# A change to a kernel

A Trainium2 kernel in raw Bass. Each change is traced through the code before it is run; then its result is given, and at the end why.

## The inputs

From the reference program:

~~~python
D_MODEL = 1024
BATCH = 1
SEQ = 1024
DEPTH = 1
DEC_BATCH = 8
DEC_SEQ = 16
PAST_LEN = 256
CHUNK = 64
MIX_WIDTH = D_MODEL
POOL_WIDTH = MIX_WIDTH // 2
POOL_GROUPS = 4
POOL_GROUP_DIM = POOL_WIDTH // POOL_GROUPS
POOL_WINDOWS = (2, 4, 8, 16)
POOL_HIST = max(POOL_WINDOWS) - 1
GMLP_WIDTH = MIX_WIDTH - POOL_WIDTH
GMLP_HEADS = 4
GMLP_HEAD_DIM = GMLP_WIDTH // GMLP_HEADS
GMLP_CHUNK = 128
PEER_HEADS = 8
PEER_NKEYS = 128
PEER_EXPERTS = PEER_NKEYS * PEER_NKEYS
PEER_TOPK = 16
PEER_DKEY = 256
PEER_DHALF = PEER_DKEY // 2
PEER_BLOCK = 256
N_MOD = 6
EPS = 1e-6
kernel_name = "hybrid_pool_gmlp_peer_stream_step"
_drawn_inputs = setup_inputs
def setup_inputs(seed: int = 0) -> dict:
    key = jax.random.key(seed)
    ks = jax.random.split(key, 24)
    f32 = jnp.float32
    nrm = lambda k, shape, s: (jax.random.normal(k, shape, f32) * s).astype(f32)
    D = D_MODEL
    return {
        "x_prompt": nrm(ks[0], (BATCH, SEQ, D), 1.0),
        "x_sample": nrm(ks[1], (DEC_BATCH, DEC_SEQ, D), 1.0),
        "cache_pool": nrm(ks[2], (DEPTH, DEC_BATCH, POOL_HIST, POOL_WIDTH), 1.0),
        "c_prompt": nrm(ks[3], (BATCH, D), 1.0),
        "c_sample": nrm(ks[4], (DEC_BATCH, D), 1.0),
        "w_ada": nrm(ks[5], (DEPTH, D, N_MOD * D), 0.5 * D ** -0.5),
        "b_ada": nrm(ks[6], (DEPTH, N_MOD * D), 0.01),
        "g_norm1": 1.0 + nrm(ks[7], (DEPTH, D), 0.02),
        "w_in": nrm(ks[8], (DEPTH, D, POOL_WIDTH + 2 * GMLP_WIDTH), D ** -0.5),
        "pool_w": nrm(ks[9], (DEPTH, POOL_GROUPS, POOL_GROUP_DIM, POOL_GROUP_DIM), POOL_GROUP_DIM ** -0.5),
        "pool_scale": 1.0 + nrm(ks[10], (DEPTH, POOL_WIDTH), 0.02),
        "gmlp_norm_g": 1.0 + nrm(ks[11], (DEPTH, GMLP_WIDTH), 0.02),
        "gmlp_ws": nrm(ks[12], (DEPTH, GMLP_HEADS, GMLP_CHUNK, GMLP_CHUNK), GMLP_CHUNK ** -0.5),
        "gmlp_bs": nrm(ks[13], (DEPTH, GMLP_HEADS, GMLP_CHUNK), 0.02),
        "w_out": nrm(ks[14], (DEPTH, MIX_WIDTH, D), MIX_WIDTH ** -0.5),
        "g_norm2": 1.0 + nrm(ks[15], (DEPTH, D), 0.02),
        "peer_wq": nrm(ks[16], (DEPTH, D, PEER_HEADS * PEER_DKEY), D ** -0.5),
        "peer_keys": nrm(ks[17], (DEPTH, PEER_HEADS, 2, PEER_NKEYS, PEER_DHALF), PEER_DHALF ** -0.5),
        "peer_u": nrm(ks[18], (DEPTH, PEER_EXPERTS, D), D ** -0.5),
        "peer_v": nrm(ks[19], (DEPTH, PEER_EXPERTS, D), PEER_HEADS ** -0.5),
        "g_final": 1.0 + nrm(ks[20], (D,), 0.02),
    }
def setup_inputs(seed=0):
    import zlib
    import numpy as np
    out = dict(_drawn_inputs(seed))
    spreads = {}
    factors = {'b_ada': 4.083,
     'g_norm1': 2.884,
     'pool_scale': 8.0,
     'gmlp_norm_g': 7.663,
     'gmlp_bs': 22.408,
     'g_norm2': 24.644,
     'g_final': 8.916}
    for name, (base, spread) in spreads.items():
        noise = np.random.default_rng([zlib.crc32(name.encode()), seed]).standard_normal(out[name].shape)
        drawn = base * np.exp(spread * noise) if base else spread * noise
        out[name] = __import__('jax').numpy.asarray(drawn.astype(out[name].dtype))
    for name, factor in factors.items():
        out[name] = (out[name] * factor).astype(out[name].dtype)
    return out
~~~

## The kernel

This version passes the check below. Parts that the changes do not touch are left out, as marked.

~~~python
import concourse.bass as bass
from concourse import mybir
from contextlib import ExitStack
F32 = mybir.dt.float32
F32R = mybir.dt.float32r
BF16 = mybir.dt.bfloat16
U32 = mybir.dt.uint32
ALU = mybir.AluOpType
ACT = mybir.ActivationFunctionType
AX = mybir.AxisListType
P = 128
D = 1024
KD = D // P
HALF = 512
PROMPT_TILES = 8
TILES = 9
PICKED = 4
DENSE = TILES - PICKED
STREAMS, STEP = 8, 16
HIST = 15
ZW = 1536
GROUPS = 4
HEADS = 8
TOPK = 16
NKEYS = 128
BLOCK = 64
BLOCKS = DENSE * P // BLOCK
BATCH = 8
NEG = -3.0e38
EPS = 1e-6
MODS = 6
SHIFT1, SCALE1, GATE1, SHIFT2, SCALE2, GATE2 = range(MODS)
SHARED = KD * ZW
# ... lines 34 to 36 left out
        self.eng, self.sem, self.base, self.n = eng, sem, 0, 0
    def loop(self, base):
        self.base, self.n = base, 0
# ... lines 40 to 47 left out
def sems(nc, stage, names):
    made = {n: nc.alloc_semaphore(name=f"{stage}_{n}") for n in names.split()}
    return type("Sems", (), made)
def input_weights(shared):
    return shared[:, :].rearrange("p (k n) -> p k n", k=KD)
def query_weights(shared, b):
# ... lines 54 to 62 stand in the diff
def sbuf(nc, ctx, name, shape, dtype=F32):
    return ctx.enter_context(nc.sbuf_tensor(name, shape, dtype))
def psum(nc, ctx, name, shape, dtype=F32):
    return ctx.enter_context(nc.psum_tensor(name, shape, dtype))
def modulation(nc, ctx, c_prompt, c_sample, w_ada, b_ada, g1, g2, ident_in, w_in, shared, mod_rows):
    S = sems(nc, "mod", "c_in ident bias norm_g silu cT_ps cT w0 w1 w2 rows_ps rows scaled stored w_in")
# ... lines 69 to 71 left out
    with ExitStack() as mem:
# ... lines 73 to 75 left out
        ident = sbuf(nc, mem, "ident_a", [P, P])
# ... lines 77 to 79 left out
        rows = sbuf(nc, mem, "mod_rows_sb", [NC, MODS, D])
# ... lines 81 to 86 left out
        def _(sp):
# ... lines 88 to 149 left out
        self.half = j + offset // 2
        self.s = offset % 2
        known = isinstance(j, int)
        self.first = known and self.n == 0
        self.last = self.sample = known and self.n == TILES - 1
# ... lines 155 to 159 left out
    S = sems(nc, "mix", "passed consts early mods_in mods_sample w_out_in x0 x1 r0 r1 ws_ps ws_sb wm bs_rep zero "
                             "sumsq mean rstd h_scaled h hT_ps hT z_ps zp zu zv v_squared v_summed vmean vrstd "
                             "v_scaled vn diff diffT pool pool_mixed gmlp_ps s_biased gmlp_mixed mix mix_read "
                             "x1_ready sumsq2 mean2 rstd2 h2_scaled h2 h2T_ps h2T x1_out0 x1_out1 h2_out h2T_out outs wq")
# ... lines 164 to 169 left out
        ident = sbuf(nc, mem, "ident_b", [P, P])
# ... lines 171 to 183 left out
        sumsq = sbuf(nc, mem, "sumsq", [P, 1])
        mean = sbuf(nc, mem, "mean", [P, 1])
        rstd = sbuf(nc, mem, "rstd", [P, 1])
# ... lines 187 to 192 left out
        uT = sbuf(nc, mem, "uT", [P, GROUPS, P])
# ... lines 194 to 588 left out
def routing(nc, ctx, wq, keys, u_table, v_table, ident_in, shared, h2_rows, h2T_tiles, gate_blocks, picks):
    S = sems(nc, "route", "passed consts wq experts_in iota h2 keys_ps keysT q_ps q qT_ps qT scores "
                               "scores_used shifted exp gate_ready keyed slotsT_ps slotsT left_hot left "
                               "right_hot right place_ps placed out0 out1 dve expert picked row_in used "
                               "u0 u1 u2 u3 u4 u5 u6 u7")
# ... lines 594 to 596 left out
    SUMS = NW + NARROW * 4
    with ExitStack() as mem:
# ... lines 599 to 601 left out
        ident = sbuf(nc, mem, "ident_c", [P, P])
# ... lines 603 to 611 left out
        pair = sbuf(nc, mem, "pair", [P, HEADS, TOPK])
# ... lines 613 to 633 left out
        stored = [S.out0, S.out1]
        ids, idsT, gatesT, acts = picks
        fetched = dense[0][:, :, :].rearrange("p (n i) j -> p n (i j)", n=8)
        token_row = dense[1][:, 0:D // BLOCK, :].rearrange("p i j -> p (i j)")
        row_loaded = [S.u0, S.u1, S.u2, S.u3, S.u4, S.u5, S.u6, S.u7]
        SLOTS = HEADS * TOPK
        BATCHES = P // BATCH
# ... lines 641 to 659 left out
        def _(sp):
# ... lines 661 to 670 left out
            def store(d):
                for half in range(2):
                    sp.wait_ge(S.placed, d * 32 + 2 + 16 * (half + 1))
                    sp.dma_start(gate_blocks[bass.ds(d * 2 + half, 1), :, :, :].rearrange("a p i j -> p (a i j)"),
                                 dense[half][:, :, :].rearrange("p i j -> p (i j)")).then_inc(stored[half], 16)
            for t in range(1, TILES - 1):
                load_h2(t)
            store(0)
# ... lines 679 to 686 stand in the diff
            for d in range(2, DENSE):
                store(d)
            sp.wait_ge(S.experts_in, (3 + DENSE) * 16)
            for half in range(2):
                sp.wait_ge(stored[half], DENSE * 16)
        @block.gpsimd
        def _(pool):
            pool.iota(iota_rank[:, :, :], pattern=[[1, TOPK], [0, TOPK]], base=0, channel_multiplier=0,
                      allow_small_or_imprecise_dtypes=True).then_inc(S.iota, 1)
            pool.iota(iota_keys[:, :, :], pattern=[[1, NKEYS], [0, BATCH]], base=0, channel_multiplier=0,
                      allow_small_or_imprecise_dtypes=True).then_inc(S.iota, 1)
            def fetch(slot):
                if slot >= 8:
                    pool.wait_ge(S.used, slot - 7)
                pool.indirect_dma_start(
                    out=fetched[:, slot % 8, :], out_offset=None, in_=u_table,
                    in_offset=bass.IndirectOffsetOnAxis(ap=ids[:, 0, slot:slot + 1], axis=0))\
# ... lines 704 to 723 left out
        def _(act):
# ... lines 725 to 788 left out
        def _(dve):
# ... lines 790 to 897 left out
            def expert_ids(t):
                dve.wait_ge(S.keyed, t + 1)
                nc.vector.scalar_tensor_tensor(out=slots[:, 0, :, :], in0=slots[:, 0, :, :], scalar=float(NKEYS),
                                               in1=slots[:, 1, :, :], op0=ALU.mult, op1=ALU.add).then_inc(S.expert, 1)
                dve.wait_ge(S.expert, t + 1)
                nc.vector.tensor_copy(ids[:, t, :], slots[:, 0, :, :].rearrange("p h k -> p (h k)"))\
                    .then_inc(S.picked, 1)
            def use(slot):
# ... lines 906 to 912 stand in the diff
                own.then(nc.vector.reciprocal(total[:, :], total[:, :]))
                nc.vector.tensor_tensor(slots[:, 2, :, :], soft[:, :, :],
                                        total[:, :].rearrange("p (h o) -> p h o", o=1)
                                        .to_broadcast([P, HEADS, TOPK]), ALU.mult).then_inc(S.gate_ready, 1)
# ... lines 917 to 953 left out
        def _(pe):
# ... lines 955 to 1029 left out
                product(0, b, range(2, KD))
                if b:
                    scores(0, b - 1)
# ... lines 1033 to 1044 stand in the diff
    TOKENS = DENSE * P
    GROUPS_A = 2
    GROUP = TOKENS // GROUPS_A
    OUTPUTS = 2 * DENSE
# ... lines 1049 to 1073 stand in the diff
        sumsq = sbuf(nc, mem, "sumsq_d", [P, TILES])
# ... lines 1075 to 1163 stand in the diff
                if n + 4 < TILES:
                    sp.wait_ge(S.summed, n + 1)
                    load_x1(n + 4)
                if n >= 2:
                    sp.wait_ge(S.final, n - 1)
                    store(FINAL[n - 2])
            for n in (TILES - 2, TILES - 1):
                sp.wait_ge(S.final, n + 1)
                store(FINAL[n])
            sp.wait_ge(S.stored, TILES * 16)
# ... lines 1174 to 1212 stand in the diff
            for n in range(TILES + 1):
                if n < TILES:
                    t = FINAL[n]
                    if t >= PICKED:
                        pool.wait_ge(S.y_free, RING + (PAIRS - 1) * OUTPUTS + (t - PICKED) * 2 + 2)
                    elif t == PICKED - 1:
                        pool.wait_ge(S.sums, PICKED * 2)
# ... lines 1220 to 1227 left out
        def _(act):
            def split_h(t):
                nc.scalar.activation(h_hi[:, :, t * P:(t + 1) * P], h_raw[t].rearrange("p (k t) -> p k t", k=KD),
                                     ACT.Copy).then_inc(S.h_hi, 1)
            def uT(e, s):
                act.wait_ge(S.uT_ps, e + 2)
                wait(act, S.act_ps, e * GROUPS_A - GROUPS_A)
# ... lines 1235 to 1277 stand in the diff
                    .then_inc(S.uT_hi, 1)
            for t in range(DENSE):
                split_h(t)
            pairs(act, pair)
            take_sums(PICKED - 1)
# ... lines 1283 to 1289 left out
        def _(dve):
            dve.sem_inc(S.y_free, RING)
            def uT(e, s):
                for n in range(2):
                    dve.wait_ge(S.uT_hi, e * 2 + n + 1)
                    part = slice(n * 4, n * 4 + 4)
                    nc.vector.tensor_tensor(uT_lo[s][:, part, :], uT_ps[:, part, :], uT_hi[s][:, part, :].bitcast(F32),
# ... lines 1297 to 1377 stand in the diff
                pair(c)
            def add_x1(n):
                t = FINAL[n]
                dve.wait_ge(S.weighted, n + 1)
                dve.wait_ge((S.x1_0, S.x1_1, S.x1_2, S.x1_3)[n % 4], n // 4 * 16 + 16)
                nc.vector.tensor_tensor(total(t), total(t), x1[n % 4], ALU.add).then_inc(S.summed, 1)
# ... lines 1384 to 1387 left out
            def normed(n):
# ... lines 1389 to 1392 left out
                nc.vector.scalar_tensor_tensor(out=total(t), in0=total(t), scalar=rstd[:, n:n + 1], in1=g_last,
                                               op0=ALU.mult, op1=ALU.mult).then_inc(S.final, 1)
            def finish(n):
                if 1 <= n <= TILES:
                    add_x1(n - 1)
                if 2 <= n <= TILES + 1:
# ... lines 1399 to 1474 stand in the diff
        mod_rows = nc.dram_tensor("mod_rows", (1 + STREAMS, MODS, D), F32, kind="Internal").ap()
        x1_rows = nc.dram_tensor("x1_rows", (TILES, P, D), F32, kind="Internal").ap()
        h2T_tiles = nc.dram_tensor("h2T_tiles", (TILES, P, D), F32, kind="Internal").ap()
        h2_rows = nc.dram_tensor("h2_rows", (TILES, P, D), F32, kind="Internal").ap()
        sums_rows = nc.dram_tensor("sums_rows", (PICKED, P, D), F32, kind="Internal").ap()
        gate_blocks = nc.dram_tensor("gate_blocks", (BLOCKS, P, NKEYS, BLOCK), F32, kind="Internal").ap()
        shared = ctx.enter_context(nc.sbuf_tensor("shared", [P, SHARED], F32))
        with nc.cleanup_on_exit():
            modulation(nc, ctx, a["c_prompt"], a["c_sample"], a["w_ada"][0], a["b_ada"][0], a["g_norm1"][0],
                       a["g_norm2"][0], a["identity"], a["w_in"][0], shared, mod_rows)
            mixing(nc, ctx, a["x_prompt"], a["x_sample"], a["cache_pool"], a["pool_w"][0],
                   a["pool_scale"][0], a["gmlp_norm_g"][0], a["gmlp_ws"][0], a["gmlp_bs"][0], a["w_out"][0],
# ... lines 1487 to 1493 stand in the diff
                h2_rows, sums_rows, gate_blocks, picks, y_prompt, y_sample)
_INS = ['x_prompt', 'x_sample', 'cache_pool', 'c_prompt', 'c_sample', 'w_ada', 'b_ada', 'g_norm1', 'w_in', 'pool_w',
        'pool_scale', 'gmlp_norm_g', 'gmlp_ws', 'gmlp_bs', 'w_out', 'g_norm2', 'peer_wq', 'peer_keys', 'peer_u',
# ... lines 1497 to 1532 left out
~~~

## The check

Each version is built for the chip and then run in the instruction-level simulator with its race detector on. The run must end, and the outputs must be finite and agree with the reference within bounds. A version can fail by a data race, a semaphore race, a deadlock, NaN or inf, wrong values, a read of memory that it has not written, or a refusal by the build. The simulator fills memory that was never written with NaN and refuses most reads of bytes that still belong to an earlier tile.

## Change 1, to the kernel above

~~~diff
--- before.py
+++ after.py
@@ -54,9 +54,9 @@
     return shared[:, b * KD * HALF:(b + 1) * KD * HALF].rearrange("p (k n) -> p k n", k=KD)
 def expert_memory(shared):
     ff = shared[:, 0:DENSE * D].rearrange("p (t d) -> p t d", t=DENSE)
-    u0, u1, v = (shared[:, (DENSE + n) * D:(DENSE + n + 1) * D] for n in range(3))
+    u0, u1, row = (shared[:, (DENSE + n) * D:(DENSE + n + 1) * D] for n in range(3))
     rows = [shared[:, (DENSE + 3 + n) * D:(DENSE + 4 + n) * D] for n in range(4)]
-    return ff, [u0, u1], v, rows
+    return ff, [u0, u1], row, rows
 def wait(eng, sem, value):
     if not isinstance(value, int) or value > 0:
         eng.wait_ge(sem, value)
@@ -679,8 +679,8 @@
             load_h2(TILES - 1)
             store(1)
             sp.wait_ge(S.q_ps, TILES * 4)
-            ff, u, v, rows = expert_memory(shared)
-            for dst, src in ((u[0], u_table[0:P, :]), (u[1], u_table[P:2 * P, :]), (v, v_table[0:P, :])):
+            ff, u, row, rows = expert_memory(shared)
+            for dst, src in ((u[0], u_table[0:P, :]), (u[1], u_table[P:2 * P, :]), (row, h2_rows[1, :, :])):
                 sp.dma_start(dst, src).then_inc(S.experts_in, 16)
             for d in range(DENSE):
                 sp.dma_start(ff[:, d, :], h2T_tiles[PICKED + d, :, :]).then_inc(S.experts_in, 16)
@@ -906,7 +906,7 @@
                 dve.wait_ge(row_loaded[slot % 8], slot // 8 * 16 + 16)
                 nc.vector.tensor_tensor_reduce(out=fetched[:, slot % 8, :], in0=fetched[:, slot % 8, :], in1=token_row,
                                                scale=1.0, scalar=0.0, op0=ALU.mult, op1=ALU.add,
-                                               accum_out=acts[:, 0, slot:slot + 1]).then_inc(S.used, 1)
+                                               accum_out=acts[:, slot:slot + 1]).then_inc(S.used, 1)
             def softmax(t):
                 dve.wait_ge(S.exp, t + 1)
                 own.then(nc.vector.tensor_reduce(total[:, :], soft[:, :, :], AX.X, ALU.add))
@@ -1033,12 +1033,19 @@
             turn(0, 3)
             scores(0, 3)
             periods(pe, period)
+def whole_and_rest(nc, mem, name, width):
+    names = [[f"{name}_{{}}{j}{s}" for s in range(2)] for j in range(2)]
+    with ExitStack() as again:
+        whole = [[sbuf(nc, again, n.format("all"), [P, width])[:, :] for n in row] for row in names]
+    rest = [[sbuf(nc, mem, n.format("lo"), [P, width], F32R)[:, :] for n in row] for row in names]
+    return whole, rest
 def experts(nc, ctx, u_table, v_table, g_final, ident_in, shared, mod_rows, x1_rows, h2_rows, sums_rows, gate_blocks,
             picks, y_prompt, y_sample):
-    S = sems(nc, "exp", "passed consts zero h_hi h_lo u0 u1 gates vld uT_ps uT_hi uT_lo act_ps gelu "
-                             "m m_hi m_lo v_hi v_lo y_ps y_free g_last gate2_0 gate2_1 x1_0 x1_1 x1_2 x1_3 weighted summed "
-                             "sumsq mean rstd final stored eye_in eye row_in row0 row1 row2 row3 used kept quad0 quad1 "
-                             "turned slot_act mT spread mixed sums sums_out sums0 sums1 sums2")
+    S = sems(nc, "exp", "passed consts zero h_hi h_lo u0 u1 gates0 gates1 v00 v01 v10 v11 uT_ps uT_hi uT_lo act_ps gelu "
+                             "m m_hi m_lo v_hi0 v_hi1 v_lo0 v_lo1 y_ps y_free g_last gate2_0 gate2_1 "
+                             "x1_0 x1_1 x1_2 x1_3 weighted summed "
+                             "sumsq mean rstd final stored column row_in row0 row1 row2 row3 used quad0 quad1 "
+                             "turned slot_act mT spread0 spread1 mixed0 mixed1 sums sums_out sums0 sums1 sums2")
     EXPERTS = NKEYS * NKEYS
     EB = EXPERTS // P
     PAIRS = EB // 2
@@ -1049,25 +1056,22 @@
     RING = 2
     SEGMENT = PAIRS // PICKED
     PER_PAIR = P // SEGMENT
+    DOTS = (PICKED - 1) * P
     with ExitStack() as mem:
-        ff, u, v, rows = expert_memory(shared)
+        ff, u, token_row, rows = expert_memory(shared)
         ids, idsT, gatesT, acts = picks
         ident = sbuf(nc, mem, "ident_d", [P, P])
         h_hi = sbuf(nc, mem, "h_hi", [P, KD, TOKENS], F32R)
         h_lo = sbuf(nc, mem, "h_lo", [P, KD, TOKENS], F32R)
         uT_hi = [sbuf(nc, mem, f"uT_hi{s}", [P, KD, P], F32R) for s in range(2)]
         uT_lo = [sbuf(nc, mem, f"uT_lo{s}", [P, KD, P], F32R) for s in range(2)]
-        gates = sbuf(nc, mem, "gates", [P, BLOCKS, 2, BLOCK])
-        g = sbuf(nc, mem, "g", [P, TOKENS])
-        m_hi = [sbuf(nc, mem, f"m_hi{s}", [P, TOKENS], F32R) for s in range(3)]
-        m_lo = [sbuf(nc, mem, f"m_lo{s}", [P, TOKENS], F32R) for s in range(3)]
-        v_hi = [sbuf(nc, mem, f"v_hi{s}", [P, D], F32R) for s in range(3)]
-        v_lo = [sbuf(nc, mem, f"v_lo{s}", [P, D], F32R) for s in range(3)]
-        token_row = sbuf(nc, mem, "token_row", [P, D])
-        quads = [[sbuf(nc, mem, f"quad{g}{q}", [P, D]) for q in range(4)] for g in range(2)]
-        sums = sbuf(nc, mem, "sums", [P, D])
-        eye = sbuf(nc, mem, "eye", [P, 32, 32], BF16)
-        slot_act = sbuf(nc, mem, "slot_act", [P, P])
+        gates = [sbuf(nc, mem, f"gates{s}", [P, BLOCKS, 2, BLOCK]) for s in range(2)]
+        m_hi = [[sbuf(nc, mem, f"m_hi{j}{s}", [P, TOKENS], F32R)[:, :] for s in range(2)] for j in range(2)]
+        v_hi = [[sbuf(nc, mem, f"v_hi{j}{s}", [P, D], F32R)[:, :] for s in range(2)] for j in range(2)]
+        m_all, m_lo = whole_and_rest(nc, mem, "m", TOKENS)
+        v_all, v_lo = whole_and_rest(nc, mem, "v", D)
+        quads = [[sbuf(nc, mem, f"quad{g}{q}", [P, D])[:, :] for q in range(4)] for g in range(2)]
+        column = sbuf(nc, mem, "column", [P, 32])
         mT = sbuf(nc, mem, "mT", [P, P])
         spread = sbuf(nc, mem, "spread", [P, 2, 4, 32])
         power = sbuf(nc, mem, "power_d", [P, 1])
@@ -1075,89 +1079,98 @@
         mean = sbuf(nc, mem, "mean_d", [P, TILES])
         rstd = sbuf(nc, mem, "rstd_d", [P, TILES])
         h_raw = [ff[:, t, :] for t in range(DENSE)]
+        sums = quads[1][0]
         x1 = [u[0], u[1], rows[0], rows[1]]
         g_last = rows[2]
-        gate2 = [v, rows[3]]
+        gate2 = [token_row, rows[3]]
         squares = uT_hi[1][:, :, :].rearrange("p k t -> p (k t)")
         FINAL = [*range(PICKED - 1), *range(PICKED, TILES), PICKED - 1]
         def total(t):
             if t >= PICKED:
                 return ff[:, t - PICKED, :]
-            return sums[:, :] if t == PICKED - 1 else quads[0][t][:, :]
+            return sums if t == PICKED - 1 else quads[0][t]
+        u_loaded = [S.u0, S.u1]
+        v_loaded = [[S.v00, S.v01], [S.v10, S.v11]]
+        gates_loaded = [S.gates0, S.gates1]
         sums_in = [S.sums0, S.sums1, S.sums2]
         row_loaded = [S.row0, S.row1, S.row2, S.row3]
         quad_loaded = [S.quad0, S.quad1]
+        v_hi_done, v_lo_done = [S.v_hi0, S.v_hi1], [S.v_lo0, S.v_lo1]
+        spread_done = [S.spread0, S.spread1]
+        mixed = [S.mixed0, S.mixed1]
         uT_ps = psum(nc, mem, "uT_ps", [P, KD, P])
         a_ps = [psum(nc, mem, f"a_ps{n}", [P, HALF]) for n in range(GROUPS_A)]
         y_ps = [psum(nc, mem, f"y_ps{n}", [P, HALF]) for n in range(RING)]
         picked_ps = [psum(nc, mem, f"picked_ps{n}", [P, HALF]) for n in range(2)]
         block = mem.enter_context(nc.Block())
-        def buffer(j, parity):
-            return 2 if j else parity
         def pairs(eng, pair):
             for s in range(PICKED):
-                pair(s * SEGMENT, 0, opens=s)
-                with eng.Fori(0, SEGMENT // 2 - 1) as i:
-                    pair(i * 2 + (s * SEGMENT + 1), 1)
-                    pair(i * 2 + (s * SEGMENT + 2), 0)
-                pair(s * SEGMENT + SEGMENT - 1, 1)
+                pair(s * SEGMENT, 0, s * SEGMENT // 2, opens=s)
+                looped = SEGMENT // 2 - 1 - int(s == PICKED - 1)
+                with eng.Fori(0, looped) as i:
+                    pair(i * 2 + (s * SEGMENT + 1), 1, i + s * SEGMENT // 2)
+                    pair(i * 2 + (s * SEGMENT + 2), 0, i + (s * SEGMENT // 2 + 1))
+                for c in range(looped * 2 + 1, SEGMENT):
+                    pair(s * SEGMENT + c, c % 2, (s * SEGMENT + c) // 2)
         @block.sync
         def _(sp):
-            for loaded in (S.u0, S.u1, S.vld):
+            for loaded in (S.u0, S.u1, S.row_in):
                 sp.sem_inc(loaded, 16)
             sp.dma_start(ident[:, :], ident_in).then_inc(S.consts, 16)
-            sp.dma_start(sums[:, :].rearrange("p (c k) -> p c k", c=32),
-                         ident_in[0:32, 0:32].partition_broadcast(P)).then_inc(S.eye_in, 16)
-            sp.dma_start(token_row[:, :], h2_rows[1, :, :]).then_inc(S.row_in, 16)
-            u_loaded = [S.u0, S.u1]
             def load_u(e, s):
                 wait(sp, S.uT_ps, e)
                 sp.dma_start(u[s], u_table[bass.ds(e * P, P), :]).then_inc(u_loaded[s], 16)
-            def load_v(e):
-                wait(sp, S.v_lo, e)
-                sp.dma_start(v, v_table[bass.ds(e * P, P), :]).then_inc(S.vld, 16)
-            def load_gates(c):
-                wait(sp, S.m, c * 2 * GROUPS_A)
-                sp.dma_start(gates[:, :, :, :],
+            def load_v(c, parity, j):
+                sp.dma_start(v_all[j][parity], v_table[bass.ds((c * 2 + j) * P, P), :])\
+                    .then_inc(v_loaded[j][parity], 16)
+            def load_gates(c, parity):
+                sp.dma_start(gates[parity][:, :, :, :],
                              gate_blocks[:, :, bass.ds(c * 2, 2), :].rearrange("n p i j -> p n (i j)"))\
-                    .then_inc(S.gates, 16)
+                    .then_inc(gates_loaded[parity], 16)
             def store(t):
                 if t < PROMPT_TILES:
                     dst = y_prompt[0, t * P:(t + 1) * P, :]
                 else:
                     dst = y_sample.rearrange("b t d -> (b t) d")
                 sp.dma_start(dst, total(t)).then_inc(S.stored, 16)
-            def pair(c, parity, opens=None):
+            def pair(c, parity, half, opens=None):
                 last = isinstance(c, int) and c == PAIRS - 1
-                if not (isinstance(c, int) and c == 0):
-                    load_u(c * 2 + 1, 1)
-                    load_v(c * 2)
                 if opens is not None and 1 <= opens < PICKED - 1:
                     sp.wait_ge(S.used, opens * P)
-                    sp.dma_start(token_row[:, :], h2_rows[opens + 1, :, :]).then_inc(S.row_in, 16)
+                    sp.dma_start(token_row, h2_rows[opens + 1, :, :]).then_inc(S.row_in, 16)
                 if not last:
-                    load_u(c * 2 + 2, 0)
-                load_v(c * 2 + 1)
+                    load_u(c * 2 + 3, 1)
                 if opens:
                     sp.wait_ge(S.sums, opens * 2)
-                    sp.dma_start(sums_rows[opens - 1, :, :], sums[:, :]).then_inc(S.sums_out, 16)
+                    sp.dma_start(sums_rows[opens - 1, :, :], sums).then_inc(S.sums_out, 16)
                 if not last:
-                    load_gates(c + 1)
-            load_gates(0)
+                    wait(sp, S.m, c * 2 * GROUPS_A)
+                    load_gates(c + 1, 1 - parity)
+                if not (isinstance(c, int) and c >= PAIRS - 2):
+                    load_u(c * 2 + 4, 0)
+                if not last:
+                    wait(sp, S.y_ps, c * OUTPUTS)
+                    for j in range(2):
+                        load_v(c + 1, 1 - parity, j)
+            for j in range(2):
+                load_v(0, 0, j)
+            load_gates(0, 0)
+            load_u(2, 0)
             pairs(sp, pair)
             def load_x1(n):
                 sp.dma_start(x1[n % 4], x1_rows[FINAL[n], :, :]).then_inc(x1_loaded[n % 4], 16)
             x1_loaded = [S.x1_0, S.x1_1, S.x1_2, S.x1_3]
+            sp.wait_ge(S.used, DOTS)
             sp.dma_start(g_last, g_final.partition_broadcast(P)).then_inc(S.g_last, 16)
+            sp.dma_start(gate2[0], mod_rows[0, GATE2, :].partition_broadcast(P)).then_inc(S.gate2_0, 16)
             for b in range(STREAMS):
                 sp.dma_start(gate2[1][b * STEP:(b + 1) * STEP, :], mod_rows[1 + b, GATE2, :].partition_broadcast(STEP))\
                     .then_inc(S.gate2_1, 16)
             sp.wait_ge(S.uT_ps, EB + 1)
             for n in range(4):
                 load_x1(n)
-            sp.wait_ge(S.v_lo, EB)
-            sp.dma_start(gate2[0], mod_rows[0, GATE2, :].partition_broadcast(P)).then_inc(S.gate2_0, 16)
-            sp.wait_ge(S.mixed, PAIRS * 2)
+            sp.wait_ge(S.mixed0, PAIRS)
+            sp.wait_ge(S.sums_out, 16 * (PICKED - 1))
             for t in range(PICKED - 1):
                 sp.dma_start(total(t), sums_rows[t, :, :]).then_inc(sums_in[t], 16)
             for n in range(TILES):
@@ -1174,39 +1187,49 @@
         @block.gpsimd
         def _(pool):
             pool.memset(power[:, :], -0.5).then_inc(S.zero, 1)
-            def split_v(c, j):
-                e = c * 2 + j
-                b = buffer(j, c % 2)
-                pool.wait_ge(S.v_hi, e + 1)
-                nc.gpsimd.tensor_tensor(v_lo[b][:, :], v, v_hi[b][:, :].bitcast(F32), ALU.subtract).then_inc(S.v_lo, 1)
-            def fetch_u(t, slot):
-                n = (t - 1) * P + slot
+            pool.iota(column[:, :], pattern=[[1, 32]], base=0, channel_multiplier=0,
+                      allow_small_or_imprecise_dtypes=True).then_inc(S.column, 1)
+            def split_v(c):
+                pool.wait_ge(S.v_hi1, c + 1)
+                nc.gpsimd.tensor_tensor(v_lo[1][c % 2], v_all[1][c % 2], v_hi[1][c % 2].bitcast(F32),
+                                        ALU.subtract).then_inc(S.v_lo1, 1)
+            def fetch_u(n):
+                if n >= DOTS:
+                    return
                 if n >= 4:
                     pool.wait_ge(S.used, n - 3)
+                t, slot = n // P + 1, n % P
                 pool.indirect_dma_start(
                     out=rows[n % 4], out_offset=None, in_=u_table,
                     in_offset=bass.IndirectOffsetOnAxis(ap=ids[:, t, slot:slot + 1], axis=0))\
                     .then_inc(row_loaded[n % 4], 16)
-            def fetch_quad(c, half):
-                t, at = c // SEGMENT, c % SEGMENT * 2 + half
-                if c:
-                    pool.wait_ge(S.mixed, (c - 1) * 2 + half + 1)
-                for q in range(4):
-                    token = q * 32 + at
-                    pool.indirect_dma_start(
-                        out=quads[half][q][:, :], out_offset=None, in_=v_table,
-                        in_offset=bass.IndirectOffsetOnAxis(ap=idsT[:, t, token:token + 1], axis=0))\
-                        .then_inc(quad_loaded[half], 16)
+            def fetch_v(c, half, q):
+                t, token = c // SEGMENT, q * 32 + c % SEGMENT * 2 + half
+                if c and half == 1 and q == 0:
+                    pool.wait_ge(S.sums_out, t * 16) if t else None
+                pool.indirect_dma_start(
+                    out=quads[half][q], out_offset=None, in_=v_table,
+                    in_offset=bass.IndirectOffsetOnAxis(ap=idsT[:, t, token:token + 1], axis=0))\
+                    .then_inc(quad_loaded[half], 16)
+            def fetch_half(c, half, n):
+                if c and c < PAIRS:
+                    pool.wait_ge(mixed[half], c)
+                for step, q in enumerate((1, 2, None, 3, None, None, 0, None)):
+                    if q is None:
+                        fetch_u(n)
+                        n += 1
+                    elif c < PAIRS:
+                        fetch_v(c, half, q)
+            for n in range(4):
+                fetch_u(n)
+            for q in (1, 2, 3, 0):
+                fetch_v(0, 0, q)
             pool.wait_ge(S.h_lo, DENSE)
             pool.memset(ff[:, :, :], 0.0).then_inc(S.zero, 1)
             for c in range(PAIRS):
-                t, at = c // SEGMENT + 1, c % SEGMENT * PER_PAIR
-                for half in range(2):
-                    if t < PICKED:
-                        for n in range(PER_PAIR // 2):
-                            fetch_u(t, at + half * (PER_PAIR // 2) + n)
-                    fetch_quad(c, half)
-                    split_v(c, half)
+                fetch_half(c, 1, c * PER_PAIR + 4)
+                fetch_half(c + 1, 0, c * PER_PAIR + 8)
+                split_v(c)
             pool.wait_ge(S.gate2_0, 16)
             pool.wait_ge(S.gate2_1, 16 * STREAMS)
             pool.wait_ge(S.zero, 2)
@@ -1235,43 +1258,40 @@
                 for n in range(2):
                     nc.scalar.activation(uT_hi[s][:, n * 4:n * 4 + 4, :], uT_ps[:, n * 4:n * 4 + 4, :], ACT.Copy)\
                         .then_inc(S.uT_hi, 1)
-            def split_v(c, parity, j):
-                e = c * 2 + j
-                act.wait_ge(S.vld, e * 16 + 16)
-                if j:
-                    wait(act, S.y_ps, c * OUTPUTS)
-                nc.scalar.activation(v_hi[buffer(j, parity)][:, :], v, ACT.Copy).then_inc(S.v_hi, 1)
-            def weigh(c, parity, j):
-                e = c * 2 + j
-                wait(act, S.m_lo, e * GROUPS_A)
-                for n in range(GROUPS_A):
-                    act.wait_ge(S.act_ps, e * GROUPS_A + n + 1)
-                    nc.scalar.activation(g[:, n * GROUP:(n + 1) * GROUP], a_ps[n][:, 0:GROUP], ACT.Gelu)\
-                        .then_inc(S.gelu, 1)
-                act.wait_ge(S.m, e * GROUPS_A + GROUPS_A)
-                nc.scalar.activation(m_hi[buffer(j, parity)][:, :], g[:, :], ACT.Copy).then_inc(S.m_hi, 1)
+            def split_v(parity, half, j):
+                act.wait_ge(v_loaded[j][parity], half * 16 + 16)
+                nc.scalar.activation(v_hi[j][parity], v_all[j][parity], ACT.Copy).then_inc(v_hi_done[j], 1)
+            def gelu(c, parity, j, n):
+                act.wait_ge(S.act_ps, (c * 2 + j) * GROUPS_A + n + 1)
+                nc.scalar.activation(m_all[j][parity][:, n * GROUP:(n + 1) * GROUP], a_ps[n][:, 0:GROUP],
+                                     ACT.Gelu).then_inc(S.gelu, 1)
+            def round_m(c, parity, j):
+                act.wait_ge(S.m, (c * 2 + j) * GROUPS_A + GROUPS_A)
+                nc.scalar.activation(m_hi[j][parity], m_all[j][parity], ACT.Copy).then_inc(S.m_hi, 1)
             def take_sums(t):
-                act.wait_ge(S.mixed, (t + 1) * SEGMENT * 2)
-                wait(act, S.sums_out, t * 16)
-                if t == 0:
-                    act.wait_ge(S.eye, 1)
+                act.wait_ge(S.mixed1, (t + 1) * SEGMENT)
                 for n in range(2):
                     nc.scalar.activation(sums[:, n * HALF:(n + 1) * HALF], picked_ps[n][:, :], ACT.Copy)\
                         .then_inc(S.sums, 1)
-            def pair(c, parity, opens=None):
-                uT(c * 2 + 1, 1)
+            def pair(c, parity, half, opens=None):
                 if opens:
                     take_sums(opens - 1)
-                split_v(c, parity, 0)
-                weigh(c, parity, 0)
+                uT(c * 2 + 1, 1)
+                if not (isinstance(c, int) and c <= 1):
+                    act.wait_ge(S.y_ps, (c - 1) * OUTPUTS)
+                gelu(c, parity, 0, 0)
                 if opens is not None:
                     act.wait_ge(S.turned, opens + 1)
-                    wait(act, S.mT, opens)
-                    nc.scalar.activation(slot_act[:, :], picked_ps[0][:, 0:P], ACT.Gelu).then_inc(S.slot_act, 1)
+                    nc.scalar.activation(mT[:, :], picked_ps[0][:, 0:P], ACT.Gelu).then_inc(S.slot_act, 1)
+                gelu(c, parity, 0, 1)
+                round_m(c, parity, 0)
                 if not (isinstance(c, int) and c == PAIRS - 1):
                     uT(c * 2 + 2, 0)
-                split_v(c, parity, 1)
-                weigh(c, parity, 1)
+                split_v(parity, half, 0)
+                gelu(c, parity, 1, 0)
+                split_v(parity, half, 1)
+                gelu(c, parity, 1, 1)
+                round_m(c, parity, 1)
             act.wait_ge(S.uT_ps, 2)
             for n in range(2):
                 nc.scalar.activation(uT_hi[0][:, n * 4:n * 4 + 4, :], uT_ps[:, n * 4:n * 4 + 4, :], ACT.Copy)\
@@ -1297,81 +1317,103 @@
                                             ALU.subtract).then_inc(S.uT_lo, 1)
             def weigh(c, j, n):
                 dve.wait_ge(S.gelu, (c * 2 + j) * GROUPS_A + n + 1)
-                dve.wait_ge(S.gates, c * 16 + 16)
-                part = g[:, n * GROUP:(n + 1) * GROUP].rearrange("p (n j) -> p n j", j=BLOCK)
+                dve.wait_ge(gates_loaded[c % 2], c // 2 * 16 + 16)
+                part = m_all[j][c % 2][:, n * GROUP:(n + 1) * GROUP]\
+                    .rearrange("p (n j) -> p n j", j=BLOCK)
                 per = GROUP // BLOCK
-                nc.vector.tensor_tensor(part, part, gates[:, n * per:(n + 1) * per, j, :], ALU.mult).then_inc(S.m, 1)
-            def rest(c, j, n):
-                b = buffer(j, c % 2)
+                nc.vector.tensor_tensor(part, part, gates[c % 2][:, n * per:(n + 1) * per, j, :], ALU.mult)\
+                    .then_inc(S.m, 1)
+            def rest(c, j):
                 dve.wait_ge(S.m_hi, c * 2 + j + 1)
-                part = slice(n * GROUP, (n + 1) * GROUP)
-                nc.vector.tensor_tensor(m_lo[b][:, part], g[:, part], m_hi[b][:, part].bitcast(F32), ALU.subtract)\
-                    .then_inc(S.m_lo, 1)
-            def collect(c, between):
-                for n in range(OUTPUTS):
-                    dve.wait_ge(S.y_ps, c * OUTPUTS + n + 1)
-                    part = ff[:, n // 2, (n % 2) * HALF:(n % 2 + 1) * HALF]
-                    nc.vector.tensor_tensor(part, part, y_ps[n % RING][:, :], ALU.add).then_inc(S.y_free, 1)
-                    if n in between:
-                        between[n]()
+                nc.vector.tensor_tensor(m_lo[j][c % 2], m_all[j][c % 2], m_hi[j][c % 2].bitcast(F32),
+                                        ALU.subtract).then_inc(S.m_lo, 1)
+            def split_v(c):
+                dve.wait_ge(S.v_hi0, c + 1)
+                nc.vector.tensor_tensor(v_lo[0][c % 2], v_all[0][c % 2], v_hi[0][c % 2].bitcast(F32),
+                                        ALU.subtract).then_inc(S.v_lo0, 1)
+            def collect(c, n):
+                if c < 0:
+                    return
+                dve.wait_ge(S.y_ps, c * OUTPUTS + n + 1)
+                part = ff[:, n // 2, (n % 2) * HALF:(n % 2 + 1) * HALF]
+                nc.vector.tensor_tensor(part, part, y_ps[n % RING][:, :], ALU.add).then_inc(S.y_free, 1)
             def use(c, k):
-                t, slot = c // SEGMENT + 1, c % SEGMENT * PER_PAIR + k
-                n = (t - 1) * P + slot
+                n = c * PER_PAIR + k
+                if n >= DOTS:
+                    return
+                t, slot = n // P + 1, n % P
                 if slot == 0:
                     dve.wait_ge(S.row_in, t * 16)
+                    dve.wait_ge(S.turned, t)
                 dve.wait_ge(row_loaded[n % 4], n // 4 * 16 + 16)
-                nc.vector.tensor_tensor_reduce(out=rows[n % 4], in0=rows[n % 4], in1=token_row[:, :],
+                nc.vector.tensor_tensor_reduce(out=rows[n % 4], in0=rows[n % 4], in1=token_row,
                                                scale=1.0, scalar=0.0, op0=ALU.mult, op1=ALU.add,
-                                               accum_out=acts[:, t, slot:slot + 1]).then_inc(S.used, 1)
-            def spread_pair(c):
-                t, at = c // SEGMENT, c % SEGMENT * 2
-                if at == 0:
-                    dve.wait_ge(S.slot_act, t + 1)
-                    nc.vector.tensor_tensor(mT[:, :], slot_act[:, :], gatesT[:, t, :], ALU.mult).then_inc(S.mT, 1)
-                    dve.wait_ge(S.mT, t + 1)
+                                               accum_out=acts[:, slot:slot + 1]).then_inc(S.used, 1)
+            def weigh_slots(t):
+                dve.wait_ge(S.slot_act, t + 1)
+                nc.vector.tensor_tensor(mT[:, :], mT[:, :], gatesT[:, t, :], ALU.mult).then_inc(S.mT, 1)
+                dve.wait_ge(S.mT, t + 1)
+            def spread_half(c, half):
+                if c >= PAIRS:
+                    return
+                at = c % SEGMENT * 2 + half
                 if c:
-                    dve.wait_ge(S.mixed, c * 2)
-                nc.vector.tensor_tensor(
-                    spread[:, :, :, :],
-                    mT[:, :].rearrange("p (q c) -> p c q", q=4)[:, at:at + 2, :]
-                    .rearrange("p c (q o) -> p c q o", o=1).to_broadcast([P, 2, 4, 32]),
-                    eye[:, at:at + 2, :].rearrange("p c (o k) -> p c o k", o=1).to_broadcast([P, 2, 4, 32]), ALU.mult)\
-                    .then_inc(S.spread, 1)
+                    dve.wait_ge(mixed[half], c)
+                nc.vector.scalar_tensor_tensor(
+                    out=spread[:, half, :, :],
+                    in0=column[:, :].rearrange("p (o k) -> p o k", o=1).to_broadcast([P, 4, 32]), scalar=float(at),
+                    in1=mT[:, :].rearrange("p (q c) -> p q c", q=4)[:, :, at:at + 1].to_broadcast([P, 4, 32]),
+                    op0=ALU.is_equal, op1=ALU.mult).then_inc(spread_done[half], 1)
             def pair(c):
+                opens, closes = c % SEGMENT == 0, (c + 1) % SEGMENT == 0
                 uT(c * 2 + 1, 1)
-                fetches = c // SEGMENT < PICKED - 1
-                early = 5 if c % SEGMENT else 0
-                if fetches:
-                    for k in range(early):
-                        use(c, k)
-                steps = {}
-                for n in range(GROUPS_A):
-                    steps[1 + n * 2] = lambda n=n: weigh(c, 0, n)
-                    steps[6 + n * 2] = lambda n=n: rest(c, 0, n)
-                if c:
-                    collect(c - 1, steps)
+                if not opens:
+                    use(c, 0)
+                    use(c, 1)
+                weigh(c, 0, 0)
+                collect(c - 1, 0)
+                collect(c - 1, 1)
+                if opens:
+                    weigh_slots(c // SEGMENT)
+                    spread_half(c, 0)
                 else:
-                    for n in sorted(steps):
-                        steps[n]()
+                    use(c, 2)
+                spread_half(c, 1)
+                weigh(c, 0, 1)
+                collect(c - 1, 2)
+                collect(c - 1, 3)
+                rest(c, 0)
+                use(c, 0 if opens else 3)
+                collect(c - 1, 4)
+                if opens:
+                    use(c, 1)
+                collect(c - 1, 5)
                 if c + 1 < PAIRS:
                     uT(c * 2 + 2, 0)
-                if fetches:
-                    for k in range(early, PER_PAIR):
-                        use(c, k)
-                spread_pair(c)
-                for n in range(GROUPS_A):
-                    weigh(c, 1, n)
-                for n in range(GROUPS_A):
-                    rest(c, 1, n)
+                if opens:
+                    use(c, 2)
+                    use(c, 3)
+                use(c, 4)
+                weigh(c, 1, 0)
+                collect(c - 1, 6)
+                use(c, 5)
+                collect(c - 1, 7)
+                split_v(c)
+                use(c, 6)
+                weigh(c, 1, 1)
+                collect(c - 1, 8)
+                collect(c - 1, 9)
+                use(c, 7)
+                rest(c, 1)
+                if not closes:
+                    spread_half(c + 1, 0)
             uT(0, 0)
             for t in range(DENSE):
                 dve.wait_ge(S.h_hi, t + 1)
                 tok = slice(t * P, (t + 1) * P)
                 nc.vector.tensor_tensor(h_lo[:, :, tok], h_raw[t].rearrange("p (k t) -> p k t", k=KD),
                                         h_hi[:, :, tok].bitcast(F32), ALU.subtract).then_inc(S.h_lo, 1)
-            dve.wait_ge(S.eye_in, 16)
-            nc.vector.tensor_copy(eye[:, :, :], sums[:, :].rearrange("p (c k) -> p c k", c=32)).then_inc(S.eye, 1)
-            dve.wait_ge(S.eye, 1)
+            dve.wait_ge(S.column, 1)
             for c in range(PAIRS):
                 if c == 1:
                     dve.wait_ge(S.zero, 2)
@@ -1399,76 +1441,88 @@
                     mean_of(n - 2)
                 if 3 <= n:
                     normed(n - 3)
-            collect(PAIRS - 1, {at: lambda n=n: finish(n) for n, at in enumerate((1, 2, 3, 4, 6, 8))})
+            steps = {1: 0, 2: 1, 3: 2, 4: 3, 6: 4, 8: 5}
+            for n in range(OUTPUTS):
+                collect(PAIRS - 1, n)
+                if n in steps:
+                    finish(steps[n])
             for n in range(6, TILES + 3):
                 finish(n)
         @block.tensor
         def _(pe):
             pe.sem_inc(S.uT_ps, 1)
             pe.wait_ge(S.consts, 16)
-            u_loaded = [S.u0, S.u1]
             def transpose_u(e, c, s):
                 pe.wait_ge(u_loaded[s], c * 16 + 16)
                 wait(pe, S.uT_lo, e * 2)
                 for k in range(KD):
                     last = nc.tensor.transpose(uT_ps[:, k, :], u[s][:, k * P:(k + 1) * P], ident[:, :])
                 last.then_inc(S.uT_ps, 1)
-            def first_product(e, s):
-                pe.wait_ge(S.uT_lo, e * 2 + 2)
-                for n in range(GROUPS_A):
-                    if isinstance(e, int) and e == 0:
-                        pe.wait_ge(S.h_lo, (3, DENSE)[n])
-                    wait(pe, S.gelu, e * GROUPS_A - (GROUPS_A - 1) + n)
-                    tok = slice(n * GROUP, (n + 1) * GROUP)
-                    for k in range(KD):
-                        for m, (lhs, rhs) in enumerate(((uT_lo, h_hi), (uT_hi, h_lo), (uT_hi, h_hi))):
-                            last = nc.tensor.matmul(a_ps[n][:, 0:GROUP], lhs[s][:, k, :], rhs[:, k, tok],
-                                                    start=k == 0 and m == 0, stop=k == KD - 1 and m == 2)
-                    last.then_inc(S.act_ps, 1)
-            def second_product(c, parity):
-                pe.wait_ge(S.m_lo, c * (2 * GROUPS_A) + 2 * GROUPS_A)
-                pe.wait_ge(S.v_lo, c * 2 + 2)
-                for n in range(OUTPUTS):
+            def first_product(e, s, n):
+                if n == 0:
+                    pe.wait_ge(S.uT_lo, e * 2 + 2)
+                if isinstance(e, int) and e == 0:
+                    pe.wait_ge(S.h_lo, (3, DENSE)[n])
+                wait(pe, S.gelu, e * GROUPS_A - (GROUPS_A - 1) + n)
+                tok = slice(n * GROUP, (n + 1) * GROUP)
+                for k in range(KD):
+                    for m, (lhs, rhs) in enumerate(((uT_lo, h_hi), (uT_hi, h_lo), (uT_hi, h_hi))):
+                        last = nc.tensor.matmul(a_ps[n][:, 0:GROUP], lhs[s][:, k, :], rhs[:, k, tok],
+                                                start=k == 0 and m == 0, stop=k == KD - 1 and m == 2)
+                last.then_inc(S.act_ps, 1)
+            def second_product(c, parity, outputs):
+                if isinstance(c, int) and c < 0:
+                    return
+                if outputs.start == 0:
+                    pe.wait_ge(S.m_lo, c * 2 + 2)
+                    pe.wait_ge(S.v_lo0, c + 1)
+                    pe.wait_ge(S.v_lo1, c + 1)
+                for n in outputs:
                     tok = slice(n // 2 * P, (n // 2 + 1) * P)
                     col = slice((n % 2) * HALF, (n % 2 + 1) * HALF)
                     pe.wait_ge(S.y_free, c * OUTPUTS + n + 1)
                     for j in range(2):
-                        b = buffer(j, parity)
                         for m, (lhs, rhs) in enumerate(((m_lo, v_hi), (m_hi, v_lo), (m_hi, v_hi))):
-                            last = nc.tensor.matmul(y_ps[n % RING][:, :], lhs[b][:, tok], rhs[b][:, col],
+                            last = nc.tensor.matmul(y_ps[n % RING][:, :], lhs[j][parity][:, tok],
+                                                    rhs[j][parity][:, col],
                                                     start=j == 0 and m == 0, stop=j == 1 and m == 2)
                     last.then_inc(S.y_ps, 1)
             def turn_acts(t):
                 if t:
                     pe.wait_ge(S.used, t * P)
                     pe.wait_ge(S.sums, t * 2)
-                nc.tensor.transpose(picked_ps[0][:, 0:P], acts[:, t, :], ident[:, :]).then_inc(S.turned, 1)
-            def mix_picked(c, opens, closes):
-                pe.wait_ge(S.spread, c + 1)
-                for half in range(2):
-                    pe.wait_ge(quad_loaded[half], c * 64 + 64)
-                    for n in range(2):
-                        for q in range(4):
-                            last = nc.tensor.matmul(picked_ps[n][q * 32:(q + 1) * 32, :], spread[:, half, q, :],
-                                                    quads[half][q][:, n * HALF:(n + 1) * HALF],
-                                                    start=opens and half == 0, stop=closes and half == 1)
-                    last.then_inc(S.mixed, 1)
-            def pair(c, parity, opens=None):
-                first = isinstance(c, int) and c == 0
+                nc.tensor.transpose(picked_ps[0][:, 0:P], acts[:, :], ident[:, :]).then_inc(S.turned, 1)
+            def mix_picked(c, half, opens, closes):
+                pe.wait_ge(spread_done[half], c + 1)
+                pe.wait_ge(quad_loaded[half], c * 64 + 64)
+                for n in range(2):
+                    for q in range(4):
+                        last = nc.tensor.matmul(picked_ps[n][q * 32:(q + 1) * 32, :], spread[:, half, q, :],
+                                                quads[half][q][:, n * HALF:(n + 1) * HALF],
+                                                start=opens and half == 0, stop=closes and half == 1)
+                last.then_inc(mixed[half], 1)
+            def pair(c, parity, half, opens=None):
                 final = isinstance(c, int) and c == PAIRS - 1
+                flags = (opens is not None, isinstance(c, int) and c % SEGMENT == SEGMENT - 1)
                 transpose_u(c * 2 + 1, c, 1)
-                first_product(c * 2, 0)
-                if not first:
-                    second_product(c - 1, 1 - parity)
+                first_product(c * 2, 0, 0)
+                second_product(c - 1, 1 - parity, range(0, 2))
                 if opens is not None:
                     turn_acts(opens)
+                first_product(c * 2, 0, 1)
+                second_product(c - 1, 1 - parity, range(2, 4))
+                mix_picked(c, 0, *flags)
+                second_product(c - 1, 1 - parity, range(4, 6))
                 if not final:
                     transpose_u(c * 2 + 2, c + 1, 0)
-                first_product(c * 2 + 1, 1)
-                mix_picked(c, opens is not None, isinstance(c, int) and opens is None)
+                first_product(c * 2 + 1, 1, 0)
+                second_product(c - 1, 1 - parity, range(6, 8))
+                first_product(c * 2 + 1, 1, 1)
+                second_product(c - 1, 1 - parity, range(8, 10))
+                mix_picked(c, 1, *flags)
             transpose_u(0, 0, 0)
             pairs(pe, pair)
-            second_product(PAIRS - 1, 1)
+            second_product(PAIRS - 1, 1, range(OUTPUTS))
 def program(nc, a, outs):
     y_prompt, y_sample, pool_prompt_out, pool_sample_out, v_sample_out = outs
     with ExitStack() as ctx:
@@ -1487,7 +1541,7 @@
                    a["peer_wq"][0], a["identity"], a["bands"], shared, mod_rows, x1_rows, h2_rows, h2T_tiles,
                    pool_prompt_out, pool_sample_out, v_sample_out)
         picks = (sbuf(nc, ctx, "ids", [P, PICKED, P], U32), sbuf(nc, ctx, "idsT", [P, PICKED, P], U32),
-                 sbuf(nc, ctx, "gatesT", [P, PICKED, P]), sbuf(nc, ctx, "acts", [P, PICKED, P]))
+                 sbuf(nc, ctx, "gatesT", [P, PICKED, P]), sbuf(nc, ctx, "acts", [P, P]))
         routing(nc, ctx, a["peer_wq"][0], a["peer_keys"][0], a["peer_u"][0], a["peer_v"][0], a["identity"], shared,
                 h2_rows, h2T_tiles, gate_blocks, picks)
         experts(nc, ctx, a["peer_u"][0], a["peer_v"][0], a["g_final"], a["identity"], shared, mod_rows, x1_rows,
~~~

### Trace

1. The diff, hunk by hunk.
 - `expert_memory`: slot 7 of `shared` becomes `row`.
 - Routing sync: loads `h2_rows[1]` there; routing `use` writes 2-D `acts`.
 - `whole_and_rest`: freed `m_all`/`v_all`, then `m_lo`/`v_lo`.
 - Semaphores split by buffer; `gates`, `m`, `v` doubled; `column` replaces `eye`; `sums` becomes `quads[1][0]`.
 - `pairs` gains `half`; the loads, Pool fetches, ACT, DVE and PE bodies are re-ordered.
 - `acts` shrinks to [P, P].

2. Space. Fixed: shared 49152, h 40960, uT 16384, quads 32768, mT 512, spread 1024, ident 512, picks 2048·3+512 = 6656. New: gates 10240, m_hi 10240, v_hi 16384, m_lo 10240, v_lo 16384, column 128. Sum 211584, plus four tiny tensors of at most 36 bytes each, well under 300 even padded. The Trainium skill gives about 208 KiB usable, 212992 bytes. It fits by about 1.1 KiB, provided the freed `whole` bytes are reused.

3. Do `m_all` and `m_lo` share bytes one for one? Both lists are built in the same order with equal widths, four bytes per element, and `again` closes before `rest` is allocated. A stack or first-fit allocator returns the same addresses, so `m_lo[j][s]` lies over `m_all[j][s]`. The subtraction `m_lo = m_all - m_hi` is element for element in place. ACT has finished reading `m_all` when `S.m_hi` reaches `c*2+j+1`.

4. When are those bytes rewritten? The gelu of pair c waits `S.y_ps >= (c-1)*OUTPUTS`: at c=2 that is 10, all of second_product(0), the last reader of parity 0. In the loop c=1 waits for 0, harmless. `load_v(c+1, 1-parity)` waits `y_ps >= c*10`, second_product(c-1), same parity. At c=0 parity 1 is untouched. `v_hi` is rewritten only after that load arrives. All are closed by y_ps.

5. Loop indices: PAIRS 64, SEGMENT 16. `looped` is 7, and 6 in the last segment, leaving ints 61, 62, 63. c=1 has half 0, c=2 half 1, c=16 half 8, c=63 half 31. `v_loaded` and `gates_loaded` need half*16+16, and each buffer's c//2+1 loads give it. At c=62 `load_u(128)` is skipped; at c=63 every load is skipped.

6. u ring: uT_ps starts at 1. `load_u(2,0)` waits 2, so transpose 0 is done. `load_u(2c+3,1)` waits 2c+3, which includes transpose 2c+1; `load_u(2c+4,0)` waits 2c+4. Transposes expect c*16+16 on slot 1 and (c+1)*16+16 on slot 0; both match with the initial 16.

7. token_row and acts. Slot 7 is filled in routing after `q_ps`, and the `experts_in` total stays 3+DENSE. `row_in` begins at 16; t=2 needs 32, loaded at c=16 after used 128, which DVE reaches at the end of pair 15. With one acts tile, could DVE overwrite slots before the transpose? At slot 0 `dve.wait_ge(S.turned, t)` holds it: t=1 needs turn_acts(0). turn_acts(1) waits used 128. No overlap.

8. Sums over `quads[1][0]`. take_sums(0) waits mixed1 16, so mix(15,1) has read the buffer. Pool refetches q=0 for c=16 only after `sums_out >= 16`. The other three quads of the half are untouched by sums. Final: t=3 writes after mixed1 64, and Pool fetches nothing for c=64. The sync reload of quads[0] waits mixed0 64 and sums_out 48.

9. mT. ACT now writes it, having lost `wait(act, S.mT, opens)`. The old readers are spread_half(15,0) and (15,1); take_sums waited mixed1 16, and PE waited both spread_done counts at 16 before that. The next tile's first spread is withheld by `closes`. DVE multiplies in place after slot_act and waits mT before spreading. picked_ps[0] is overwritten by mix(c,0) only after spread_done0, which follows slot_act.

10. Is spread legal and right? Two SBUF inputs starting at partition 0, fp32: (k == at) times mT[q*32+at], at = 2·(c%16)+half, 0 to 31. `column` is an iota 0..31 awaited through S.column. Token q*32+at in fetch_v agrees.

11. Pool fetch counts. Prologue rows 0–3; iteration c fetches 8c+4 to 8c+11, each waiting used n-3. DVE's use(c,4) needs row 8c+4, which waits used 8c+1, that is use(c,0), earlier on DVE. Rows 8c..8c+3 came in iteration c-1. At c=47 the fetch stops at 383. Each quad semaphore gains 64 per c, and the next four fetches wait `mixed[half]`, so increments do not mix.

12. Deadlock walk of pair c. DVE uT(2c+1) needs ACT uT, which needs transpose 2c+1 and act_ps 4c. weigh(c,0,0) needs first_product n=0. collect 0, 1 need second_product(c-1), released by rest(c-1,1), v_lo0 and v_lo1 of pair c-1. mix(c,0) needs spread0, issued in DVE pair c-1 or, when opening, before collect 2; mix follows outputs 2, 3. Outputs 4, 5 need collects 2, 3. uT(2c+2) follows round_m(c,0). Pool's split_v(c) waits use(c,7), which needs only v_lo1 of c-1. At c=16 Pool's q=0 waits sync's store, which waits take_sums at the start of ACT's pair and not DVE. No cycle appears. At c=0 second_product(-1) and collect(-1) return.

13. PSUM: uT 2 banks, a 2, y 2, picked 2, total 8. ACT and DVE read a uT bank in turn through uT_hi; the split first products still wait gelu 2e-1+n. Picked groups start at half 0 of an opening pair and stop at c%16 = 15; each holds its own 32-partition quadrant of the bank, and that quadrant holds no other open group, which meets the Trainium skill's PSUM accumulation rule.

14. Tail: g_last and gate2 wait used 384, x1 waits uT_ps 129, and the collect/finish interleave keeps the old positions. Some weighting lines in the tail are left out, but no removed name is seen in the printed ones.

15. No fault was met. The riskiest access is the reuse of freed bytes by m_all/v_all, closed by the matching order in `whole_and_rest` and by `act.wait_ge(S.y_ps, (c - 1) * OUTPUTS)`. Space is the next risk, with little over 1 KiB left. The forecast is a pass.

Verdict before the run: it passes the check (chance of passing: 75 in 100).

### Result

The version passed the check. It also gave the right result on a Trainium2 chip.

## Why change 1 passed

A near version failed with a semaphore race:

~~~text
SemaphoreRace: SP (I-6739) increments semaphore 151:exp_v1 from 32 to 48 and is not ordered after Activation (I-10779)'s wait for it >= 32, which can be met by SP (I-6677) (incremented it to 32) and also by this update: on hardware the wait may pass after either.
~~~

From that version to this one (the hunks that bear on the fault; 3 others are left out):

~~~diff
--- before.py
+++ after.py
@@ -1042,5 +1042,5 @@
 def experts(nc, ctx, u_table, v_table, g_final, ident_in, shared, mod_rows, x1_rows, h2_rows, sums_rows, gate_blocks,
             picks, y_prompt, y_sample):
-    S = sems(nc, "exp", "passed consts zero h_hi h_lo u0 u1 gates0 gates1 v0 v1 uT_ps uT_hi uT_lo act_ps gelu "
+    S = sems(nc, "exp", "passed consts zero h_hi h_lo u0 u1 gates0 gates1 v00 v01 v10 v11 uT_ps uT_hi uT_lo act_ps gelu "
                              "m m_hi m_lo v_hi0 v_hi1 v_lo0 v_lo1 y_ps y_free g_last gate2_0 gate2_1 "
                              "x1_0 x1_1 x1_2 x1_3 weighted summed "
@@ -1091,5 +1091,5 @@
             return sums if t == PICKED - 1 else quads[0][t]
         u_loaded = [S.u0, S.u1]
-        v_loaded = [S.v0, S.v1]
+        v_loaded = [[S.v00, S.v01], [S.v10, S.v11]]
         gates_loaded = [S.gates0, S.gates1]
         sums_in = [S.sums0, S.sums1, S.sums2]
@@ -1106,11 +1106,11 @@
         def pairs(eng, pair):
             for s in range(PICKED):
-                pair(s * SEGMENT, 0, opens=s)
+                pair(s * SEGMENT, 0, s * SEGMENT // 2, opens=s)
                 looped = SEGMENT // 2 - 1 - int(s == PICKED - 1)
                 with eng.Fori(0, looped) as i:
-                    pair(i * 2 + (s * SEGMENT + 1), 1)
-                    pair(i * 2 + (s * SEGMENT + 2), 0)
+                    pair(i * 2 + (s * SEGMENT + 1), 1, i + s * SEGMENT // 2)
+                    pair(i * 2 + (s * SEGMENT + 2), 0, i + (s * SEGMENT // 2 + 1))
                 for c in range(looped * 2 + 1, SEGMENT):
-                    pair(s * SEGMENT + c, c % 2)
+                    pair(s * SEGMENT + c, c % 2, (s * SEGMENT + c) // 2)
         @block.sync
         def _(sp):
@@ -1123,5 +1123,5 @@
             def load_v(c, parity, j):
                 sp.dma_start(v_all[j][parity], v_table[bass.ds((c * 2 + j) * P, P), :])\
-                    .then_inc(v_loaded[j], 16)
+                    .then_inc(v_loaded[j][parity], 16)
             def load_gates(c, parity):
                 sp.dma_start(gates[parity][:, :, :, :],
@@ -1259,6 +1259,6 @@
                     nc.scalar.activation(uT_hi[s][:, n * 4:n * 4 + 4, :], uT_ps[:, n * 4:n * 4 + 4, :], ACT.Copy)\
                         .then_inc(S.uT_hi, 1)
-            def split_v(c, parity, j):
-                act.wait_ge(v_loaded[j], c * 16 + 16)
+            def split_v(parity, half, j):
+                act.wait_ge(v_loaded[j][parity], half * 16 + 16)
                 nc.scalar.activation(v_hi[j][parity], v_all[j][parity], ACT.Copy).then_inc(v_hi_done[j], 1)
             def gelu(c, parity, j, n):
@@ -1288,7 +1288,7 @@
                 if not (isinstance(c, int) and c == PAIRS - 1):
                     uT(c * 2 + 2, 0)
-                split_v(c, parity, 0)
+                split_v(parity, half, 0)
                 gelu(c, parity, 1, 0)
-                split_v(c, parity, 1)
+                split_v(parity, half, 1)
                 gelu(c, parity, 1, 1)
                 round_m(c, parity, 1)
~~~

The easiest place to break is the load of `v_all`, which now runs a pair ahead. In `pair(c)` SP issues `load_v(c + 1, 1 - parity, j)` after `wait(sp, S.y_ps, c * OUTPUTS)`. That proves second_product(c-1) done, not that ACT has passed its `j = 1` wait for pair c.

The near version kept one semaphore per j, with `act.wait_ge(v_loaded[j], c * 16 + 16)`. By the counts, the message's wait for 32 on exp_v1 is pair 1's, I-6677 is pair 1's load, and I-6739 (32 to 48) is pair 2's. Pair 2's load needs only y_ps 10, from second_product(0), so both loads can be in flight. The rule behind the message: an update ordered neither after the wait nor after the increments that the wait counts may also meet it. The Trainium skill's DMA page says the same of two DMAs sharing a semaphore: the later one's early engine completions fill the count while earlier bytes are still stale.

Here `.then_inc(v_loaded[j][parity], 16)` and `half * 16 + 16` give each buffer its own count. Pair 2's load takes v10 from 16 to 32. It follows second_product(0), which waited `S.v_lo1` 1, which followed `S.v_hi1` 1, which ACT issued after its wait for 16. `gates_loaded` is likewise split by parity, its reload held by `S.m`.

The trace in hindsight. The forecast was right, but no step closed the decisive risk. Step 4 used y_ps only to protect bytes. Step 5 checked that the counts arrive ("each buffer's c//2+1 loads give it"), not whether a later load could meet a pending wait. Steps 6 and 11 did order u and quad refills after their readers.

Step 12 is false twice. "needs only v_lo1 of c-1": use(c,7) also waits for row 8c+7, fetched in the same Pool iteration, and collect(c-1,4) follows mix(c,0), which waits `quad_loaded[0]`. "and not DVE": at c=16 SP first waits `S.used` 128, a DVE count, completed in pair 15. Neither closes a cycle.

Step 3's allocator reuse was a guess; with step 2's total of 211584 bytes, the accepted build shows that the freed bytes are reused, and the passing run gives no sign of a different order. Step 14 partly rested on left-out tail lines. Step 15 credits ACT's y_ps wait for `v_all` as well as `m_all`; the rewrite of `v_all` is held by SP's own `wait(sp, S.y_ps, c * OUTPUTS)`, as step 4 had said.

To carry over. When double buffering lets a DMA be issued before the consumer has passed its wait for the previous one, check, for instance by giving each in-flight buffer its own semaphore, that each refill is ordered after the wait on its semaphore's previous count, or after the increments which that wait counts.
